# A change to a kernel

A Trainium2 kernel in Tile. Each change is traced through the code before it is run; then its result is given, and at the end why.

## The inputs

From the reference program:

~~~python
D_MODEL = 1024
BATCH = 1
SEQ = 256
DEPTH = 2
N_MIXERS = 3
D_FF = 2816
N_SUB = 3
EPS = 1e-6
A_HEADS = 8
A_DK = D_MODEL // A_HEADS
A_DV = D_MODEL // A_HEADS
A_CHUNK = 64
B_HEADS = 8
B_DH = D_MODEL // (2 * B_HEADS)
B_ROT = B_DH // 4
ROPE_THETA = 500000.0
Q_BLOCK = 128
C_WIDTH = 3
N_A = (DEPTH + 2) // N_MIXERS
N_B = (DEPTH + 1) // N_MIXERS
N_C = DEPTH // N_MIXERS
kernel_name = "hybrid_hgrn2_diffattn_shortconv_macaron"
_drawn_inputs = setup_inputs
def setup_inputs(seed: int = 0) -> dict:
    key = jax.random.key(seed)
    ks = jax.random.split(key, 24)
    D, F = D_MODEL, D_FF
    sD, sF = D ** -0.5, F ** -0.5
    n = jax.random.normal
    return {
        "x": n(ks[0], (BATCH, SEQ, D), jnp.float32),
        "c": n(ks[1], (BATCH, D), jnp.float32),
        "positions": (jnp.arange(SEQ, dtype=jnp.int32)[None, :]
                      + jax.random.randint(ks[2], (BATCH, 1), 0, 4096, dtype=jnp.int32)),
        "ada_w": n(ks[3], (DEPTH, D, 3 * N_SUB * D), jnp.float32) * (0.2 * sD),
        "ada_b": n(ks[4], (DEPTH, 3 * N_SUB * D), jnp.float32) * 0.02,
        "norm_g": 1.0 + 0.02 * n(ks[5], (DEPTH, N_SUB, D), jnp.float32),
        "ffn_wi": n(ks[6], (DEPTH, 2, D, 2 * F), jnp.float32) * sD,
        "ffn_wo": n(ks[7], (DEPTH, 2, F, D), jnp.float32) * sF,
        "a_w_in": n(ks[8], (N_A, D, 4 * D), jnp.float32) * sD,
        "a_w_out": n(ks[9], (N_A, D, D), jnp.float32) * sD,
        "a_lb": 0.5 * n(ks[10], (N_A, D), jnp.float32),
        "a_onorm": 1.0 + 0.02 * n(ks[11], (N_A, A_DV), jnp.float32),
        "b_w_in": n(ks[12], (N_B, D, 3 * D), jnp.float32) * sD,
        "b_w_out": n(ks[13], (N_B, D, D), jnp.float32) * sD,
        "b_qk_g": 1.0 + 0.02 * n(ks[14], (N_B, 2, B_DH), jnp.float32),
        "b_lam": 0.1 * n(ks[15], (N_B, 4, B_DH), jnp.float32),
        "b_subln": 1.0 + 0.02 * n(ks[16], (N_B, 2 * B_DH), jnp.float32),
        "c_w_in": n(ks[17], (N_C, D, 3 * D), jnp.float32) * sD,
        "c_conv": n(ks[18], (N_C, C_WIDTH, D), jnp.float32) * (C_WIDTH ** -0.5),
        "c_w_out": n(ks[19], (N_C, D, D), jnp.float32) * sD,
    }
def setup_inputs(seed=0):
    import zlib
    import numpy as np
    out = dict(_drawn_inputs(seed))
    spreads = {}
    factors = {'a_onorm': 4.413, 'b_qk_g': 5.2, 'b_subln': 6.059}
    for name, (base, spread) in spreads.items():
        noise = np.random.default_rng([zlib.crc32(name.encode()), seed]).standard_normal(out[name].shape)
        drawn = base * np.exp(spread * noise) if base else spread * noise
        out[name] = __import__('jax').numpy.asarray(drawn.astype(out[name].dtype))
    for name, factor in factors.items():
        out[name] = (out[name] * factor).astype(out[name].dtype)
    return out
~~~

## The kernel

This version passes the check below. Parts that the changes do not touch are left out, as marked.

~~~python
import math
from contextlib import ExitStack
import numpy as np
import concourse.bass as bass
import concourse.tile as tile
from concourse import mybir
from concourse._compat import with_exitstack
F32 = mybir.dt.float32
F32R = mybir.dt.float32r
I32 = mybir.dt.int32
U32 = mybir.dt.uint32
AF = mybir.ActivationFunctionType
ALU = mybir.AluOpType
AX = mybir.AxisListType
P = 128
S = 256
D = 1024
KD = D // P
F = 2816
KF = F // P
H = 8
NSUB = 6
EPS = 1e-6
LF_MIN = -40.0
NEG = -1.0e30
START = ((1, 0, 2), (0, 0, 2), None, None, (1, 2, 2), (0, 2, 2), None, (1, 4, 2), (0, 4, 2), None, (1, 6, 2), (0, 6, 1), (0, 7, 1))
LAG_H, LAG_A, LAG_Q, STAG = 0, 3, 1, 1
LAG_S, LAG_O, LAG_N, STAGA = 1, 1, 1, 1
LAMBDA_INIT = 0.8 - 0.6 * math.exp(-0.3 * 1)
ROT = 16
WO_K = ((0, 8), (8, 8), (16, 6))
DH = 64
B_ORDER = ((0, 1), (0, 0), (1, 1), (0, 2), (1, 0), (1, 2), (2, 1), (2, 0), (2, 2), (3, 1), (3, 0), (3, 2))
LEVELS = (4, 8, 16, 32, 64)
C_ID = 0
C_BONE = C_ID + P
C_PERM = C_BONE + P
C_MASK = C_PERM + P
C_INVF = C_MASK + 3 * P
C_SIGN = C_INVF + 1
C_HALF = C_SIGN + 1
C_KM = C_HALF + 2
C_M = C_KM + 4 * P
NCONST = C_M
NALL = C_M + 8 * P
def _constants():
    kc = np.zeros((P, NALL), np.float32)
    idx = np.arange(P)
    kc[:, C_ID:C_ID + P] = np.eye(P)
    def seg(m):
        a = np.zeros((P, P), np.float32)
        for t in range(P):
            b0 = t // (2 * m) * (2 * m)
            mid = b0 + m
            if t >= mid:
                a[mid:t + 1, t] = 1
            else:
                a[t + 1:mid, t] = 1
        return a
    a4 = seg(2)
    a4[:, idx % 4 < 2] *= -1
    mats = [a4] + [seg(m) for m in LEVELS]
    mats.append((idx[:, None] > idx[None, :]).astype(np.float32))
    mats.append((idx[:, None] <= idx[None, :]).astype(np.float32))
    for i, a in enumerate(mats):
        kc[:, C_M + i * P:C_M + (i + 1) * P] = a
    kc[:, C_BONE:C_BONE + P] = idx[:, None] // DH == idx[None, :] // DH
    inv = (np.float32(500000.0) ** (-np.arange(0, ROT, 2, dtype=np.float32) / np.float32(ROT))).astype(np.float32)
    for p in range(P):
        r = p % DH
        if r < ROT:
            partner = p + ROT // 2 if r < ROT // 2 else p - ROT // 2
            kc[partner, C_PERM + p] = 1
            kc[p, C_INVF] = inv[r % (ROT // 2)]
            kc[p, C_SIGN] = -1 if r < ROT // 2 else 1
    tri = np.where(idx[:, None] >= idx[None, :], 0, NEG).astype(np.float32)
    kc[:, C_MASK:C_MASK + P] = tri
    kc[:, C_MASK + 2 * P:C_MASK + 3 * P] = tri
    kc[:DH, C_HALF] = 1
    kc[DH:, C_HALF + 1] = 1
    s, t = idx[:, None], idx[None, :]
    def lev(m):
        return (s // (2 * m) == t // (2 * m)) & (s % (2 * m) < m) & (t % (2 * m) >= m)
    for i, m in enumerate(((s // 4 == t // 4) & (s <= t), lev(4), lev(8), lev(16) | lev(32) | lev(64))):
        kc[:, C_KM + i * P:C_KM + (i + 1) * P] = m
    return kc
V_NG = 0
V_AB = V_NG + NSUB * KD
V_LB = V_AB + NSUB * 3 * KD
V_ON = V_LB + KD
V_QG = V_ON + 1
V_KG = V_QG + 1
V_SL = V_KG + 1
NVEC = V_SL + 1
@with_exitstack
def trunk(ctx: ExitStack, tc, xT_in, c_in, vecs, positions, lam_in, kc_in, ada_w, ffn_wi, ffn_wo,
          a_w_in, a_w_out, b_w_in, b_w_out, out):
    nc = tc.nc
    const = ctx.enter_context(tc.tile_pool(name="const", bufs=1))
    raws = ctx.enter_context(tc.tile_pool(name="raws", bufs=3))
    whl = ctx.enter_context(tc.tile_pool(name="whl", bufs=3))
    tmp = ctx.enter_context(tc.tile_pool(name="tmp", bufs=3))
    small = ctx.enter_context(tc.tile_pool(name="small", bufs=4))
    ps = ctx.enter_context(tc.tile_pool(name="ps", bufs=4, space=bass.MemoryType.PSUM))
    def mm_tile():
        return ps.tile([P, 512], F32, name="mm", tag="mm", bufs=5)
    def aux_tile():
        return ps.tile([P, 512], F32, name="aux", tag="aux", bufs=3)
    V, A, PE = nc.vector, nc.scalar, nc.tensor
    cact = const.tile([P, D], F32, name="cact")
    crow = raws.tile([1, D], F32, name="crow", tag="raw")
    nc.sync.dma_start(out=crow, in_=c_in.rearrange("(o k) -> o k", o=1))
    vec = const.tile([P, NVEC], F32, name="vec")
    nc.sync.dma_start(out=vec, in_=vecs)
    xT = const.tile([P, KD, S], F32, name="xT")
    kc = const.tile([P, NCONST], F32, name="kc")
    ones = const.tile([P, P], F32, name="ones")
    V.memset(ones, 1.0)
    for i in range(0, D, 512):
        cb = aux_tile()
        PE.matmul(cb, ones[0:1, :], crow[:, i:i + 512], start=True, stop=True)
        A.activation(out=cact[:, i:i + 512], in_=cb, func=AF.Silu)
    eps_t = const.tile([P, 1], F32, name="eps_t")
    V.memset(eps_t, EPS)
    one_t = const.tile([P, 1], F32, name="one_t")
    V.memset(one_t, 1.0)
    halfpi = const.tile([P, 1], F32, name="halfpi")
    V.memset(halfpi, math.pi / 2)
    ident = kc[:, C_ID:C_ID + P]
    mseg = const.tile([P, 8 * P], F32R, name="mseg")
    def load_mseg():
        mraw = raws.tile([P, 8 * P], F32, name="mraw", tag="raw")
        nc.sync.dma_start(out=mraw, in_=kc_in[:, C_M:])
        A.activation(out=mseg, in_=mraw, func=AF.Copy)
    xh = const.tile([P, KD, S + 2], F32R, name="xh")
    xl = const.tile([P, KD, S + 2], F32R, name="xl")
    V.memset(xh[:, :, S:S + 2].bitcast(F32), 0.0)
    V.memset(xl[:, :, S:S + 2].bitcast(F32), 0.0)
    hx = const.tile([P, KD, 2, S], F32R, name="hx")
    hh, hl = hx[:, :, 0], hx[:, :, 1]
    rstd = const.tile([P, S], F32, name="rstd")
    ss = const.tile([P, S], F32, name="ss")
    mod_a = {}
    sums = {}
    class Ada:
        def __init__(self, s, w, d0, n):
            self.s, self.w, self.d0, self.n = s, w, d0, n
        def dma(self):
            l, j = divmod(self.s, 3)
            u, o = divmod(self.d0, 2)
            self.raw = raws.tile([P, self.n, D], F32, name="rawa", tag="raw")
            nc.sync.dma_start(out=self.raw, in_=ada_w[l, (j * 3 + self.w) * KD // 2 + u, :, o:o + self.n])
        def dots(self):
            if (self.s, self.w) not in sums:
                sums[self.s, self.w] = small.tile([P, KD], F32, name="sums", tag=f"sums{self.w}", bufs=2)
            for d in range(self.n):
                V.tensor_tensor_reduce(out=self.raw[:, d], in0=self.raw[:, d], in1=cact, scale=1.0, scalar=0.0, op0=ALU.mult,
                                       op1=ALU.add, accum_out=sums[self.s, self.w][:, self.d0 + d:self.d0 + d + 1])
        def prep(self):
            self.dots()
            if self.d0 + self.n == KD:
                finish(self.s, self.w, slice(0, KD))
    def finish(s, w, ds):
        def vecs_of(name):
            if (name, s) not in mod_a:
                mod_a[name, s] = small.tile([P, KD], F32, name=name, tag=name, bufs=2)
            return mod_a[name, s]
        m = vecs_of(f"mod{w}")
        sm = sums[s, w]
        bias = vec[:, V_AB + (s * 3 + w) * KD:V_AB + (s * 3 + w + 1) * KD]
        V.tensor_tensor(out=m[:, ds], in0=sm[:, ds], in1=bias[:, ds], op=ALU.add)
        if w == 1:
            a = vecs_of("mod_a")
            V.scalar_tensor_tensor(out=a[:, ds], in0=m[:, ds], scalar=1.0,
                                   in1=vec[:, V_NG + s * KD:V_NG + (s + 1) * KD][:, ds], op0=ALU.add, op1=ALU.mult)
        elif w == 2:
            g = vecs_of("mod_g")
            V.tensor_scalar(out=g[:, ds], in0=m[:, ds], scalar1=1.0, scalar2=1.0 if s % 3 == 1 else 0.5,
                            op0=ALU.add, op1=ALU.mult)
    items, pos_of = [], {}
    done_dma = [0]
    done_prep = [0]
    LD, LP = 4, 2
    class W:
        def __init__(self, src, K, N):
            self.src, self.K, self.N = src, K, N
        def dma(self, pool=None):
            self.raw = (pool or raws).tile([P, self.K, self.N], F32, name="raw", tag="raw")
            nc.sync.dma_start(out=self.raw, in_=self.src)
        def prep(self):
            self.hi = whl.tile([P, self.K, self.N], F32R, name="whi", tag="whi")
            self.lo = whl.tile([P, self.K, self.N], F32R, name="wlo", tag="wlo")
            h = self.K // 2
            for sl in (slice(0, h), slice(h, self.K)):
                A.activation(out=self.hi[:, sl], in_=self.raw[:, sl], func=AF.Copy)
                V.tensor_tensor(out=self.lo[:, sl], in0=self.raw[:, sl], in1=self.hi[:, sl].bitcast(F32), op=ALU.subtract)
    def ensure(i):
        for lim, done, what in ((LD, done_dma, "dma"), (LP, done_prep, "prep")):
            while done[0] <= min(i + lim, len(items) - 1):
                j = done[0]
                done[0] += 1
                if what == "prep":
                    while done_dma[0] <= j:
                        items[done_dma[0]].dma()
                        done_dma[0] += 1
                getattr(items[j], what)()
    def get(key):
        ensure(pos_of[key])
        return items[pos_of[key]]
    def plan():
        gate = [Ada(0, 2, k, 2) for k in range(0, KD, 2)]
        for s in range(NSUB):
            l, j = divmod(s, 3)
            ws = []
            if j != 1:
# ... lines 216 to 219 left out
                for d in range(4):
                    for kh, (k0, n) in enumerate(WO_K):
                        ws.append(((s, "wo", d, kh), W(ffn_wo[l, i, d][:, k0:k0 + n], n, 256)))
            elif l == 0:
# ... lines 224 to 243 left out
            if s == 0:
                for it in START:
                    if it is None:
                        pos_of[ws[0][0]] = len(items)
                        it = ws.pop(0)[1]
                    else:
                        it = Ada(0, *it)
                    items.append(it)
            for i, (key, w) in enumerate(ws):
                pos_of[key] = len(items)
                items.append(w)
# ... lines 255 to 258 left out
    plan()
    def scaled_chunk(s, d, squares=True):
        a = mod_a["mod_a", s][:, d:d + 1]
        A.activation(out=xh[:, d, :S], in_=xT[:, d], func=AF.Copy, scale=a)
        V.scalar_tensor_tensor(out=xl[:, d, :S], in0=xT[:, d], scalar=a, in1=xh[:, d, :S].bitcast(F32),
                               op0=ALU.mult, op1=ALU.subtract)
        if squares:
            square_chunk(d)
    def square_chunk(d):
        if d == 0:
            A.activation(out=ss, in_=xT[:, d], func=AF.Square)
        else:
            sq = tmp.tile([P, S], F32, name="sq", tag="sq", bufs=2)
            A.activation(out=sq, in_=xT[:, d], func=AF.Square)
            V.tensor_tensor(out=ss, in0=ss, in1=sq, op=ALU.add)
    def shift_cols(s, ds=slice(0, KD)):
        mv = mod_a["mod0", s].rearrange("p (k o) -> p k o", o=1)[:, ds]
        hc, lc = xh[:, ds, S:S + 1], xl[:, ds, S:S + 1]
        V.tensor_copy(out=hc, in_=mv)
        V.tensor_tensor(out=lc, in0=mv, in1=hc.bitcast(F32), op=ALU.subtract)
    def inv_rms(out_t, sum_ps, n, w=S):
        fact(out=out_t, in_=sum_ps, func=AF.Ln, scale=1.0 / n, bias=eps_t)
        fact(out=out_t, in_=out_t, func=AF.Exp, scale=-0.5)
    def finish_norm():
        pm = aux_tile()
        PE.matmul(pm[:, :S], ones, ss, start=True, stop=True)
        inv_rms(rstd, pm[:, :S], D)
    tab, users = [], []
    def table(name):
        with ExitStack() as es:
            for u in users:
                es.enter_context(tc.issue_after(u))
            ins = A.preload_act_table_set(name)
        tc.keep_in_program_order(ins)
        users.clear()
        tab[:] = [ins.ins]
    def fact(**kw):
        with tc.issue_after(tab[0]):
            users.append(A.activation(**kw).ins)
    def mm3(acc, w, k, c0, rh, rl, start, stop):
        wh, wl = w.hi[:, k, c0:c0 + P], w.lo[:, k, c0:c0 + P]
        PE.matmul(acc, wh, rh, start=start, stop=False)
        PE.matmul(acc, wh, rl, start=False, stop=False)
        PE.matmul(acc, wl, rh, start=False, stop=stop)
    def mm2(acc, w, k, c0, x2, start, stop):
        wh, wl = w.hi[:, k, c0:c0 + P], w.lo[:, k, c0:c0 + P]
        both = x2.rearrange("p a s -> p (a s)")
        if not stop:
            PE.matmul(acc, wh, both, start=start, stop=False)
        PE.matmul(acc[:, :S], wl, x2[:, 0], start=False, stop=False)
        if stop:
            PE.matmul(acc, wh, both, start=start, stop=True)
    def joined(acc):
        t = tmp.tile([P, S], F32, name="post", tag="post", bufs=6)
        A.activation(out=t, in_=acc[:, S:], func=AF.Copy)
        V.tensor_tensor(out=t, in0=acc[:, :S], in1=t, op=ALU.add)
        return t
    def in_two(w, c):
        acc = mm_tile()
        for k in range(KD):
            mm2(acc, w, k, c * P, hx[:, k], k == 0, k == KD - 1)
        return joined(acc), None
    def in_tile(w, c0, lo=0, hi=KD, acc=None):
        acc = acc if acc is not None else mm_tile()
        for k in range(lo, hi):
            mm3(acc[:, :S + 2], w, k, c0, xh[:, k, :], xl[:, k, :], k == 0, k == KD - 1)
        return acc
    def in_first(s, keys):
        todo = [(w, c * P) for w in (get(k) for k in keys) for c in range(2)]
        acc = [in_tile(w, c0, 0, KD - 1) for w, c0 in todo[:2]]
        finish_norm()
        acc += [in_tile(w, c0) for w, c0 in todo[2:]]
        for (w, c0), t in zip(todo[:2], acc):
            in_tile(w, c0, KD - 1, KD, t)
        res = [scaled(t) for t in acc]
        normed(s)
        return res
    def scaled(acc):
        c = small.tile([P, 1], F32, name="col", tag="col", bufs=8)
        V.tensor_copy(out=c, in_=acc[:, S:S + 1])
        t = tmp.tile([P, S], F32, name="post", tag="post", bufs=6)
        V.tensor_tensor(out=t, in0=acc[:, :S], in1=rstd, op=ALU.mult)
        return t, c
    def in_second(keys):
        return [scaled(in_tile(w, c * P)) for w in (get(k) for k in keys) for c in range(2)]
    def in_one(w, c, second=False):
        if second:
            return scaled(in_tile(w, c * P))
        acc = mm_tile()
        for k in range(KD):
            mm3(acc[:, :S], w, k, c * P, hh[:, k], hl[:, k], k == 0, k == KD - 1)
        return acc[:, :S], None
    def in_values(w, v):
        for t in range(2):
            tl = slice(t * P, (t + 1) * P)
            acc = mm_tile()
            for k in range(KD):
                xh_, xl_, wh, wl = hh[:, k, tl], hl[:, k, tl], w.hi[:, k], w.lo[:, k]
                PE.matmul(acc[:, :2 * P], xh_, wh, start=k == 0, stop=False)
                PE.matmul(acc[:, :2 * P], xl_, wh, start=False, stop=False)
                PE.matmul(acc[:, :2 * P], xh_, wl, start=False, stop=k == KD - 1)
            A.activation(out=v[:, t], in_=acc[:, :2 * P].rearrange("p (c b) -> p c b", b=P), func=AF.Copy)
            yield
    def in_rest(s, keys):
        return [in_two(w, c) for w in (get(k) for k in keys) for c in range(2)]
    def drive(filler, active):
        def turn():
            for th in list(active):
                if next(th, active) is active:
                    active.remove(th)
        for _ in filler:
            turn()
        while active:
            turn()
    def lag(n, gen):
        def run(*a):
            for _ in range(n):
                yield
            yield from gen(*a)
        return run
    def mixer_out(s, yh, yl, late):
# ... lines 380 to 382 left out
        for w, c0 in todo:
            acc.append(mm_tile())
            for k in range(H - 2):
                mm3(acc[-1][:, :S], w, k, c0, yh[k], yl[k], k == 0, False)
                if k == H // 2 - 2:
                    yield
# ... lines 389 to 392 left out
        for d in range(KD):
            if d < 4:
                for k in (H - 2, H - 1):
                    mm3(acc[d][:, :S], todo[d][0], k, todo[d][1], yh[k], yl[k], False, k == H - 1)
                residual(s, d, acc[d])
                continue
# ... lines 399 to 403 left out
    def normed(s):
        for d in range(KD):
            t = tmp.tile([P, S], F32, name="hn", tag="hn", bufs=3)
            V.scalar_tensor_tensor(out=t, in0=xT[:, d], scalar=mod_a["mod_a", s][:, d:d + 1], in1=rstd,
                                   op0=ALU.mult, op1=ALU.mult)
            b = mod_a["mod0", s][:, d:d + 1]
            A.activation(out=hh[:, d], in_=t, func=AF.Identity, bias=b)
            V.scalar_tensor_tensor(out=hl[:, d], in0=t, scalar=b, in1=hh[:, d].bitcast(F32),
                                   op0=ALU.add, op1=ALU.subtract)
    def act(out_, src, func, **kw):
        ap, col = src
        if col is not None:
            kw["bias"] = col
        (fact if func == AF.Silu else A.activation)(out=out_, in_=ap, func=func, **kw)
    def residual(s, d, acc):
        V.scalar_tensor_tensor(out=xT[:, d], in0=acc[:, :S], scalar=mod_a["mod_g", s][:, d:d + 1], in1=xT[:, d],
                               op0=ALU.mult, op1=ALU.add)
        if s + 1 < NSUB:
            scaled_chunk(s + 1, d)
        else:
            nc.sync.dma_start(out=out[d * P:(d + 1) * P, :], in_=xT[:, d])
    def split(hi, lo, src):
        A.activation(out=hi, in_=src, func=AF.Copy)
        V.tensor_tensor(out=lo, in0=src, in1=hi.bitcast(F32), op=ALU.subtract)
    def out_product(s, ws_of, K, y2):
# ... lines 429 to 441 left out
    def ffn(s, first=None):
        with tc.tile_pool(name=f"ffn{s}", bufs=1, reuse_waits="tile") as fp:
            a2 = []
            for f2 in range(KF // 2):
# ... lines 446 to 461 left out
                if s == 0 and f2 == 8:
                    next(angles, None)
                    table("silu_and_others")
                for c in range(2):
                    f = f2 * 2 + c
                    gs = tmp.tile([P, S], F32, name="gs", tag="gs")
                    act(gs, t[c], AF.Silu)
                    us = tmp.tile([P, S], F32, name="us", tag="us")
                    up, col = t[2 + c]
                    if col is None:
                        V.tensor_tensor(out=us, in0=up, in1=gs, op=ALU.mult)
                    else:
                        V.scalar_tensor_tensor(out=us, in0=up, scalar=col, in1=gs, op0=ALU.add, op1=ALU.mult)
                    a2.append(fp.tile([P, 2, S], F32R, name=f"a{f}"))
                    split(a2[-1][:, 0], a2[-1][:, 1], us)
            table("natural_log_exp_and_others")
            out_product(s, lambda dp: [get((s, "wo", dp, i)) for i in range(len(WO_K))], KF, a2)
    def hgrn2(s):
        with tc.tile_pool(name="hg", bufs=2, reuse_waits="tile") as hp, \
                tc.tile_pool(name="hgy", bufs=1, reuse_waits="tile") as yp:
            lb = yp.tile([P, KD], F32, name="lb")
            lb1 = yp.tile([P, KD], F32, name="lb1")
            e0 = yp.tile([P, KD], F32, name="e0")
            av = vec[:, V_LB:V_LB + KD]
            V.tensor_tensor(out=e0, in0=av, in1=av, op=ALU.subtract)
            fact(out=e0, in_=e0, func=AF.Exp)
            r0 = yp.tile([P, KD], F32, name="r0")
            V.reciprocal(r0, e0)
            V.tensor_tensor(out=e0, in0=e0, in1=r0, op=ALU.mult)
            V.tensor_tensor(out=lb, in0=e0, in1=e0, op=ALU.subtract)
            V.tensor_scalar(out=lb1, in0=lb, scalar1=-1.0, scalar2=1.0, op0=ALU.mult, op1=ALU.add)
            yh = [yp.tile([P, S], F32R, name=f"yh{h}") for h in range(H)]
            yl = [yp.tile([P, S], F32R, name=f"yl{h}") for h in range(H)]
            def t2(name, n=2 * S, bufs=2):
                return hp.tile([P, n], F32, name=name, tag=name, bufs=bufs)
            def decay(p, f, lf, k_):
                fact(out=lf, in_=f, func=AF.Exp, scale=-1.0)
                fact(out=lf, in_=lf, func=AF.Ln, bias=one_t)
                fact(out=f, in_=lf, func=AF.Exp, scale=-1.0)
                for c in range(2):
                    h = 2 * p + c
                    sl = slice(c * S, (c + 1) * S)
                    V.tensor_scalar(out=f[:, sl], in0=f[:, sl], scalar1=lb1[:, h:h + 1],
                                    scalar2=lb[:, h:h + 1], op0=ALU.mult, op1=ALU.add)
                fact(out=lf, in_=f, func=AF.Ln)
                V.tensor_scalar(out=k_, in0=f, scalar1=-1.0, scalar2=1.0, op0=ALU.mult, op1=ALU.add)
            def fill():
                for p in range(4):
                    pre = in_first(s, [(s, "in", 0, 1), (s, "in", 0, 0)]) if p == 0 else None
                    f, lf, k_ = t2("f", bufs=1), t2("lf", bufs=1), t2("k")
                    v = hp.tile([P, 2, 2, P], F32, name="v")
                    qg = t2("qg", 4 * S)
                    for st, key in ((1, "f"), (0, "q"), (3, "g")):
                        for c in range(2):
                            src, col = pre.pop(0) if pre else in_one(get((s, "in", p, st)), c, p == 0)
                            sl = slice(c * S, (c + 1) * S)
                            if key == "f":
                                if col is None:
                                    V.tensor_scalar(out=f[:, sl], in0=src, scalar1=LF_MIN, scalar2=None, op0=ALU.max)
                                else:
                                    V.tensor_scalar(out=f[:, sl], in0=src, scalar1=col, scalar2=LF_MIN,
                                                    op0=ALU.add, op1=ALU.max)
                                if c == 1:
                                    decay(p, f, lf, k_)
                            else:
                                o = {"q": qg[:, sl], "g": qg[:, 2 * S + c * S:2 * S + (c + 1) * S]}[key]
                                act(o, (src, col), AF.Copy if col is None else AF.Identity)
                            yield
                    yield from in_values(get((s, "in", p, 2)), v)
                    table("silu_and_others")
                    fact(out=qg, in_=qg, func=AF.Silu)
                    table("natural_log_exp_and_others")
                    for c in range(2):
                        sl = slice(c * S, (c + 1) * S)
                        active.append(lag(STAG * c, core)(2 * p + c, qg[:, sl], k_[:, sl], lf[:, sl], v[:, :, c],
                                           qg[:, 2 * S + c * S:2 * S + (c + 1) * S]))
                yield from mixer_out(s, yh, yl, active)
            def core(h, q, k_, lf, v, g):
                tp = aux_tile()
                for t in range(2):
                    PE.transpose(tp[:, t * P:(t + 1) * P], lf[:, t * P:(t + 1) * P], ident)
                lh = hp.tile([P, S], F32R, name="lh")
                ll = hp.tile([P, S], F32R, name="ll")
                split(lh, ll, tp[:, :S])
                for _ in range(LAG_S):
                    yield
                E = hp.tile([P, 8, 2, P], F32, name="E")
                for t in range(2):
                    ga = aux_tile()
                    gb = aux_tile()
                    tl = slice(t * P, (t + 1) * P)
                    m6 = 4 * P + 2 * P
                    PE.matmul(ga, lh[:, tl], mseg[:, :4 * P], start=True, stop=False)
                    PE.matmul(ga, ll[:, tl], mseg[:, :4 * P], start=False, stop=True)
                    PE.matmul(gb[:, :2 * P], lh[:, tl], mseg[:, 4 * P:m6], start=True, stop=False)
                    PE.matmul(gb[:, :2 * P], ll[:, tl], mseg[:, 4 * P:m6], start=False, stop=True)
                    mw = mseg[:, m6 + t * P:m6 + (t + 1) * P]
                    PE.matmul(gb[:, 2 * P:3 * P], lh[:, tl], mw, start=False, stop=False, skip_group_check=True)
                    PE.matmul(gb[:, 2 * P:3 * P], ll[:, tl], mw, start=False, stop=True, skip_group_check=True)
                    fact(out=E[:, 1:5, t, :], in_=ga.rearrange("p (a b) -> p a b", b=P), func=AF.Exp)
                    fact(out=E[:, 0, t, :], in_=ga[:, :P], func=AF.Exp, scale=-1.0)
                    fact(out=E[:, 5:8, t, :], in_=gb[:, :3 * P].rearrange("p (a b) -> p a b", b=P), func=AF.Exp)
                    yield
                q2, k2 = q.rearrange("p (a b) -> p a b", b=P), k_.rearrange("p (a b) -> p a b", b=P)
                V.tensor_tensor(out=E[:, 0], in0=E[:, 0], in1=k2, op=ALU.mult)
                V.tensor_tensor(out=E[:, 1], in0=E[:, 1], in1=q2, op=ALU.mult)
                for i, m in enumerate(LEVELS):
                    ev = E[:, 2 + i].rearrange("p a b -> p (a b)").rearrange("p (n u m) -> p n u m", u=2, m=m)
                    qv = q.rearrange("p (n u m) -> p n u m", u=2, m=m)
                    kv = k_.rearrange("p (n u m) -> p n u m", u=2, m=m)
                    V.tensor_tensor(out=ev[:, :, 1], in0=ev[:, :, 1], in1=qv[:, :, 1], op=ALU.mult)
                    V.tensor_tensor(out=ev[:, :, 0], in0=ev[:, :, 0], in1=kv[:, :, 0], op=ALU.mult)
                V.tensor_tensor(out=E[:, 7, 0], in0=E[:, 7, 0], in1=k2[:, 0], op=ALU.mult)
                V.tensor_tensor(out=E[:, 7, 1], in0=E[:, 7, 1], in1=q2[:, 1], op=ALU.mult)
                for _ in range(LAG_H):
                    yield
                att = hp.tile([P, 2, P], F32, name="att")
                nc.gpsimd.memset(att, 0.0)
                pa, pb = aux_tile(), aux_tile()
                for li in range(4):
                    pp = pa if li < 2 else pb
                    o0 = (li % 2) * S
                    for t in range(2):
                        kk = E[:, 0, t] if li == 0 else E[:, 1 + li, t]
                        qq = E[:, 1, t] if li == 0 else E[:, 1 + li, t]
                        PE.matmul(pp[:, o0 + t * P:o0 + (t + 1) * P], kk, qq, start=True, stop=True)
                for t in range(2):
                    o0 = S + t * P
                    PE.matmul(pb[0:64, o0 + 64:o0 + 128], E[:, 6, t, 0:64], E[:, 6, t, 64:128], start=True, stop=True)
                    for b in (0, 64):
                        PE.matmul(pb[b:b + 32, o0 + b + 32:o0 + b + 64], E[:, 5, t, b:b + 32],
                                  E[:, 5, t, b + 32:b + 64], start=True, stop=True, tile_position=(0, b))
                for li in range(4):
                    pp = pa if li < 2 else pb
                    mask = kc[:, C_KM + li * P:C_KM + (li + 1) * P].bitcast(U32)
                    V.copy_predicated(att, mask.rearrange("p (o b) -> p o b", o=1).broadcast_to([P, 2, P]), pp[:, (li % 2) * S:(li % 2 + 1) * S].rearrange("p (a b) -> p a b", b=P))
                po = aux_tile()
                px = po[:, S:S + P]
                PE.matmul(px, E[:, 7, 0], E[:, 7, 1], start=True, stop=True)
                ax = hp.tile([P, P], F32, name="ax")
                A.activation(out=ax, in_=px, func=AF.Copy)
                for _ in range(LAG_O):
                    yield
                PE.matmul(po[:, :P], v[:, 0], att[:, 0], start=True, stop=True)
                PE.matmul(po[:, P:S], v[:, 0], ax, start=True, stop=False)
                PE.matmul(po[:, P:S], v[:, 1], att[:, 1], start=False, stop=True)
                sq = tmp.tile([P, S], F32, name="sqo", tag="gs")
                A.activation(out=sq, in_=po[:, :S], func=AF.Square)
                for _ in range(LAG_N):
                    yield
                pn = aux_tile()
                PE.matmul(pn[:, :S], ones, sq, start=True, stop=True)
                rs = tmp.tile([P, S], F32, name="rso", tag="us")
                inv_rms(rs, pn[:, :S], P)
                V.scalar_tensor_tensor(out=rs, in0=po[:, :S], scalar=vec[:, V_ON:V_ON + 1], in1=rs,
                                       op0=ALU.mult, op1=ALU.mult)
                V.tensor_tensor(out=rs, in0=rs, in1=g, op=ALU.mult)
                split(yh[h], yl[h], rs)
            active = []
            drive(fill(), active)
    def rope_tables():
        n = [0]
        def t(dt=F32):
            n[0] += 1
            return tmp.tile([P, S], dt, name="rt", tag="us" if n[0] % 2 else "gs")
        pi = t(I32)
        nc.sync.dma_start(out=pi, in_=positions.partition_broadcast(P))
        ang = tmp.tile([P, S], F32, name="ang", tag="hn", bufs=3)
        kk = tmp.tile([P, S], F32, name="kk", tag="hn", bufs=3)
        V.tensor_copy(out=ang, in_=pi)
        V.tensor_scalar(out=ang, in0=ang, scalar1=kc[:, C_INVF:C_INVF + 1], scalar2=None, op0=ALU.mult)
        magic = float(np.float32(1.5 * 2 ** 23))
        V.tensor_scalar(out=kk, in0=ang, scalar1=1.0 / (2 * math.pi), scalar2=magic, op0=ALU.mult, op1=ALU.add)
        V.tensor_scalar(out=kk, in0=kk, scalar1=-magic, scalar2=None, op0=ALU.add)
        rest = 2 * math.pi
        for i in range(7):
            part = rest
            if i < 6:
                e = math.floor(math.log2(rest))
                q = 2.0 ** (e - 5)
                part = math.floor(rest / q) * q
                rest -= part
            V.scalar_tensor_tensor(out=ang, in0=kk, scalar=-part, in1=ang, op0=ALU.mult, op1=ALU.add)
        pif = float(np.nextafter(np.float32(math.pi), np.float32(0)))
        V.tensor_scalar(out=ang, in0=ang, scalar1=pif, scalar2=-pif, op0=ALU.min, op1=ALU.max)
        yield
        table("trig_and_small")
        sn = const.tile([P, S], F32, name="sn")
        cs = const.tile([P, S], F32, name="cs")
        fact(out=sn, in_=ang, func=AF.Sin)
        V.tensor_scalar(out=sn, in0=sn, scalar1=kc[:, C_SIGN:C_SIGN + 1], scalar2=None, op0=ALU.mult)
        fact(out=cs, in_=ang, func=AF.Abs)
        fact(out=cs, in_=cs, func=AF.Sin, scale=-1.0, bias=halfpi)
        rope[:] = cs, sn
    def diff_attention(s):
        with tc.tile_pool(name="at", bufs=2, reuse_waits="tile") as hp, \
                tc.tile_pool(name="aty", bufs=1, reuse_waits="tile") as yp:
            cs, sn = rope
            lp = yp.tile([P, 4, DH], F32, name="lp")
            nc.sync.dma_start(out=lp, in_=lam_in.partition_broadcast(P))
            pr = yp.tile([P, 2, DH], F32, name="pr")
            lv = lp.rearrange("p (a b) d -> p a b d", b=2)
            V.tensor_tensor(out=pr, in0=lv[:, :, 0], in1=lv[:, :, 1], op=ALU.mult)
            dots = yp.tile([P, 2], F32, name="dots")
            V.tensor_reduce(out=dots, in_=pr, axis=AX.X, op=ALU.add)
            fact(out=dots, in_=dots, func=AF.Exp)
            nlam = yp.tile([P, 1], F32, name="nlam")
            V.scalar_tensor_tensor(out=nlam, in0=dots[:, 1:2], scalar=-LAMBDA_INIT, in1=dots[:, 0:1],
                                   op0=ALU.add, op1=ALU.subtract)
            slg = yp.tile([P, 1], F32, name="slg")
            V.tensor_scalar(out=slg, in0=vec[:, V_SL:V_SL + 1], scalar1=1.0 - LAMBDA_INIT, scalar2=None, op0=ALU.mult)
            yh = [yp.tile([P, S], F32R, name=f"byh{h}") for h in range(H)]
            yl = [yp.tile([P, S], F32R, name=f"byl{h}") for h in range(H)]
            scale = DH ** -0.5
            def fill():
                pre = in_first(s, [(s, "in", 0, 1), (s, "in", 0, 0)])
                rs = [{} for _ in range(4)]
                for n, (p, st) in enumerate(B_ORDER):
                    r = rs[p]
                    if st == 2:
                        r["v"] = hp.tile([P, 2, 2, P], F32, name="bv")
                        yield from in_values(get((s, "in", p, 2)), r["v"])
                        for c in range(2):
                            active.append(lag(STAGA * c, core)(2 * p + c, r, c))
                        continue
                    for c in range(2):
                        src = pre.pop(0) if pre else in_one(get((s, "in", p, st)), c, n == 2)
                        active.append(prep_qk(src, r, "k" if st else "q", c))
                        yield
                yield from mixer_out(s, yh, yl, active)
            def prep_qk(src, r, key, c):
                t = hp.tile([P, S], F32, name="t" + key, tag="t" + key, bufs=2)
                gcol = vec[:, (V_QG if key == "q" else V_KG):(V_QG if key == "q" else V_KG) + 1]
                sq = tmp.tile([P, S], F32, name="bsq", tag="gs")
                act(sq, src, AF.Square)
                ap, col = src
                if col is None:
                    A.activation(out=t, in_=ap, func=AF.Copy, scale=gcol)
                else:
                    V.tensor_scalar(out=t, in0=ap, scalar1=col, scalar2=gcol, op0=ALU.add, op1=ALU.mult)
                for _ in range(LAG_Q):
                    yield
                pp = aux_tile()
                PE.matmul(pp[:, S:], kc[:, C_BONE:C_BONE + P], sq, start=True, stop=True)
                PE.matmul(pp[:, :S], kc[:, C_PERM:C_PERM + P], t, start=True, stop=True)
                rs = tmp.tile([P, S], F32, name="brs", tag="us")
                inv_rms(rs, pp[:, S:], DH)
                u = hp.tile([P, S], F32, name="u" + key)
                V.tensor_tensor(out=u, in0=pp[:, :S], in1=sn, op=ALU.mult)
                V.tensor_tensor(out=t, in0=t, in1=cs, op=ALU.mult)
                V.tensor_tensor(out=u, in0=u, in1=t, op=ALU.add)
                if key == "q":
                    o = hp.tile([P, S], F32, name="bq", bufs=4)
                    V.tensor_tensor(out=o, in0=u, in1=rs, op=ALU.mult)
                    r["q", c] = o
                else:
                    V.tensor_tensor(out=u, in0=u, in1=rs, op=ALU.mult)
                    for b in range(2):
                        z = hp.tile([P, S], F32, name=f"kz{b}", bufs=4)
                        A.activation(out=z, in_=u, func=AF.Copy, scale=kc[:, C_HALF + b:C_HALF + b + 1])
                        r["k", c, b] = z
            def core(h, r, c):
                q, v = r["q", c], r["v"][:, :, c]
                segs = ((0, P, 0), (P, 2 * P, 1))
                sc = hp.tile([P, 2, 3 * P], F32, name="sc")
                mx = small.tile([P, 4], F32, name="mx", tag="mx")
                sm = small.tile([P, 4], F32, name="sm", tag="sm")
                for b in range(2):
                    pt = aux_tile()
                    kz = r["k", c, b]
                    PE.matmul(pt[:, :P], q[:, :P], kz[:, :P], start=True, stop=True)
                    PE.matmul(pt[:, P:3 * P], q[:, P:], kz, start=True, stop=True)
                    for o, n, i in segs:
                        V.tensor_tensor_reduce(out=sc[:, b, o:o + n], in0=pt[:, o:o + n],
                                               in1=kc[:, C_MASK + o:C_MASK + o + n], scale=1.0, scalar=-3.0e38,
                                               op0=ALU.add, op1=ALU.max, accum_out=mx[:, 2 * i + b:2 * i + b + 1])
                V.tensor_scalar(out=mx, in0=mx, scalar1=-scale, scalar2=None, op0=ALU.mult)
                for b in range(2):
                    for o, n, i in segs:
                        j = 2 * i + b
                        fact(out=sc[:, b, o:o + n], in_=sc[:, b, o:o + n], func=AF.Exp, scale=scale,
                                     bias=mx[:, j:j + 1], accum_out=sm[:, j:j + 1])
                V.reciprocal(sm, sm)
                sv = sm.rearrange("p (i b) -> p i b", b=2)
                V.tensor_scalar(out=sv[:, :, 1], in0=sv[:, :, 1], scalar1=nlam, scalar2=None, op0=ALU.mult)
                for o, n, i in segs:
                    A.activation(out=sc[:, 1, o:o + n], in_=sc[:, 1, o:o + n], func=AF.Copy, scale=sm[:, 2 * i + 1:2 * i + 2])
                    V.scalar_tensor_tensor(out=sc[:, 0, o:o + n], in0=sc[:, 0, o:o + n], scalar=sm[:, 2 * i:2 * i + 1],
                                           in1=sc[:, 1, o:o + n], op0=ALU.mult, op1=ALU.add)
                for _ in range(LAG_A):
                    yield
                tp = aux_tile()
                for i in range(3):
                    PE.transpose(tp[:, i * P:(i + 1) * P], sc[:, 0, i * P:(i + 1) * P], ident)
                aT = hp.tile([P, 3, P], F32, name="aT")
                A.activation(out=aT.rearrange("p a b -> p (a b)"), in_=tp[:, :3 * P], func=AF.Copy)
                yield
                po = aux_tile()
                PE.matmul(po[:, :P], v[:, 0], aT[:, 0], start=True, stop=True)
                PE.matmul(po[:, P:S], v[:, 0], aT[:, 1], start=True, stop=False)
                PE.matmul(po[:, P:S], v[:, 1], aT[:, 2], start=False, stop=True)
                sq = tmp.tile([P, S], F32, name="asq", tag="gs")
                A.activation(out=sq, in_=po[:, :S], func=AF.Square)
                yield
                pn = aux_tile()
                PE.matmul(pn[:, :S], ones, sq, start=True, stop=True)
                rs = tmp.tile([P, S], F32, name="ars", tag="us")
                inv_rms(rs, pn[:, :S], P)
                V.scalar_tensor_tensor(out=rs, in0=po[:, :S], scalar=slg, in1=rs, op0=ALU.mult, op1=ALU.mult)
                split(yh[h], yl[h], rs)
            active = []
            drive(fill(), active)
    def start():
        table("natural_log_exp_and_others")
        with tc.tile_pool(name="st", bufs=4, reuse_waits="tile") as st:
            xs = st.tile([P, KD, S + 2], F32, name="xs", bufs=1)
# ... lines 778 to 781 left out
            todo = [(w, c * P) for w in units for c in range(2)]
            pm = aux_tile()
            acc = [mm_tile() if i < 5 else aux_tile() for i in range(8)]
            def load(to):
                while done_dma[0] <= to:
                    it = items[done_dma[0]]
                    it.dma(st) if it in units else it.dma()
                    if done_dma[0] == 0:
                        for i in range(2):
                            nc.sync.dma_start(out=xT[:, 4 * i:4 * i + 4], in_=xv[:, 4 * i:4 * i + 4])
                    done_dma[0] += 1
            def squares():
                for k in range(KD):
                    sq = tmp.tile([P, S], F32, name="sq", tag="sq", bufs=2)
                    A.activation(out=sq, in_=xT[:, k], func=AF.Square)
                    PE.matmul(pm[:, :S], ones, sq, start=k == 0, stop=k == KD - 1)
                inv_rms(rstd, pm[:, :S], D)
            seen, kdone = [], [0]
            def products(w, k):
                for (u, c0), t in zip(todo, acc):
                    if u is w:
                        PE.matmul(t[:, :S + 2], w.raw[:, k, c0:c0 + P], xs[:, k], start=k == 0, stop=k == KD - 1)
            for i, it in enumerate(items[:n0]):
                load(i + LD)
                if it in units:
# ... lines 807 to 810 left out
                it.dots()
                ds = slice(it.d0, it.d0 + it.n)
                finish(0, it.w, ds)
                if it.w == 1:
# ... lines 815 to 838 left out
def kernel(**inputs):
# ... lines 840 to 843 left out
    def cols(a):
        return np.ascontiguousarray(a.reshape(-1, P).T)
    kc = _constants()
# ... lines 847 to 858 left out
    def units(w):
        w = w.reshape(*w.shape[:-2], w.shape[-2] // P, P, w.shape[-1] // 256, 256)
        return np.ascontiguousarray(np.moveaxis(w, -2, -4).swapaxes(-2, -3))
# ... lines 862 to 867 left out
    args = [nc.dram_tensor(n, a.shape, mybir.dt.from_np(a.dtype), kind="ExternalInput").ap() for n, a in arrays.items()]
    args.append(nc.dram_tensor("out_0_dram", (D, S), F32, kind="ExternalOutput").ap())
# ... lines 870 to 875 left out
~~~

## The check

Each version is built for the chip and then run in the instruction-level simulator with its race detector on. The run must end, and the outputs must be finite and agree with the reference within bounds. A version can fail by a data race, a semaphore race, a deadlock, NaN or inf, wrong values, a read of memory that it has not written, or a refusal by the build. The simulator fills memory that was never written with NaN and refuses most reads of bytes that still belong to an earlier tile. Tile gives a tile its slot at its first write; tiles of one tag take their slots in the order in which the code first writes them, while other ready work may be reordered; a deadlock over slots is found when the kernel is built.

## Change 1, to the kernel above

~~~diff
--- before.py
+++ after.py
@@ -578,19 +578,22 @@
                 att = hp.tile([P, 2, P], F32, name="att")
                 nc.gpsimd.memset(att, 0.0)
                 pa, pb = aux_tile(), aux_tile()
+                def block(out_, j, kk, qq):
+                    PE.matmul(out_[32 * j:32 * j + 32], kk, qq, start=True, stop=True, tile_position=(0, 32 * j))
                 for li in range(4):
                     pp = pa if li < 2 else pb
-                    o0 = (li % 2) * S
                     for t in range(2):
-                        kk = E[:, 0, t] if li == 0 else E[:, 1 + li, t]
-                        qq = E[:, 1, t] if li == 0 else E[:, 1 + li, t]
-                        PE.matmul(pp[:, o0 + t * P:o0 + (t + 1) * P], kk, qq, start=True, stop=True)
-                for t in range(2):
-                    o0 = S + t * P
-                    PE.matmul(pb[0:64, o0 + 64:o0 + 128], E[:, 6, t, 0:64], E[:, 6, t, 64:128], start=True, stop=True)
-                    for b in (0, 64):
-                        PE.matmul(pb[b:b + 32, o0 + b + 32:o0 + b + 64], E[:, 5, t, b:b + 32],
-                                  E[:, 5, t, b + 32:b + 64], start=True, stop=True, tile_position=(0, b))
+                        o0 = (li % 2) * S + t * P
+                        if li == 3:
+                            for j in range(2):
+                                block(pb[:, o0 + 64:o0 + 128], j, E[:, 6, t, 32 * j:32 * j + 32], E[:, 6, t, 64:])
+                            for j in (2, 0):
+                                b = slice(32 * j + 32, 32 * j + 64)
+                                block(pb[:, o0 + 32 * j + 32:o0 + 32 * j + 64], j, E[:, 5, t, 32 * j:32 * j + 32], E[:, 5, t, b])
+                        for j in range(4):
+                            b = slice(32 * j, 32 * j + 32)
+                            kk = E[:, 0, t, b] if li == 0 else E[:, 1 + li, t, b]
+                            block(pp[:, o0 + 32 * j:o0 + 32 * j + 32], j, kk, E[:, 1 + li, t, b])
                 for li in range(4):
                     pp = pa if li < 2 else pb
                     mask = kc[:, C_KM + li * P:C_KM + (li + 1) * P].bitcast(U32)
@@ -602,20 +605,25 @@
                 A.activation(out=ax, in_=px, func=AF.Copy)
                 for _ in range(LAG_O):
                     yield
-                PE.matmul(po[:, :P], v[:, 0], att[:, 0], start=True, stop=True)
-                PE.matmul(po[:, P:S], v[:, 0], ax, start=True, stop=False)
-                PE.matmul(po[:, P:S], v[:, 1], att[:, 1], start=False, stop=True)
+                PE.matmul(po[:, :P], att[:, 0], v[:, 0], start=True, stop=True)
+                PE.matmul(po[:, P:S], ax, v[:, 0], start=True, stop=False)
+                PE.matmul(po[:, P:S], att[:, 1], v[:, 1], start=False, stop=True)
                 sq = tmp.tile([P, S], F32, name="sqo", tag="gs")
                 A.activation(out=sq, in_=po[:, :S], func=AF.Square)
+                so = hp.tile([P, 2], F32, name="so")
+                V.tensor_reduce(out=so, in_=sq.rearrange("p (a d) -> p a d", d=P), axis=AX.X, op=ALU.add)
+                inv_rms(so, so, P)
+                on = tmp.tile([P, S], F32, name="on", tag="us")
+                for t in range(2):
+                    A.activation(out=on[:, t * P:(t + 1) * P], in_=po[:, t * P:(t + 1) * P], func=AF.Copy, scale=so[:, t:t + 1])
                 for _ in range(LAG_N):
                     yield
                 pn = aux_tile()
-                PE.matmul(pn[:, :S], ones, sq, start=True, stop=True)
-                rs = tmp.tile([P, S], F32, name="rso", tag="us")
-                inv_rms(rs, pn[:, :S], P)
-                V.scalar_tensor_tensor(out=rs, in0=po[:, :S], scalar=vec[:, V_ON:V_ON + 1], in1=rs,
+                for t in range(2):
+                    PE.transpose(pn[:, t * P:(t + 1) * P], on[:, t * P:(t + 1) * P], ident)
+                rs = tmp.tile([P, S], F32, name="rso", tag="gs")
+                V.scalar_tensor_tensor(out=rs, in0=pn[:, :S], scalar=vec[:, V_ON:V_ON + 1], in1=g,
                                        op0=ALU.mult, op1=ALU.mult)
-                V.tensor_tensor(out=rs, in0=rs, in1=g, op=ALU.mult)
                 split(yh[h], yl[h], rs)
             active = []
             drive(fill(), active)
~~~

### Trace

1. The diff, hunk by hunk.
- Hunk 1: the full 128×128 score matmuls into `pa`, `pb` (tag "aux", bufs=3) become 32-partition blocks through `block`, with `tile_position=(0, 32 * j)`. The level-32 and level-64 blocks move ahead of the `li == 3` diagonal blocks. Reads: `E[:, 0..6]`.
- Hunk 2a: the three `po` matmuls swap operands, so `po` becomes token × value-dim.
- Hunk 2b: new `so` ([P, 2], pool `hp`), a `tensor_reduce`, `inv_rms(so, so, P)`, and new `on` (tag "us").
- Hunk 2c: `pn` takes two transposes of `on`. `rs` moves from tag "us" to tag "gs". One multiply is dropped.

2. Which PSUM bytes do the blocks write? Each writes partitions `32j:32j+32`. For `li = 0, t = 0`, `o0 = 0`: j=0 writes partitions 0-31 × columns 0-31, and j=3 writes 96-127 × 96-127. For `li = 1, t = 1`, `o0 = 384`: the same four diagonal blocks in columns 384-511 of `pa`. For `li = 3, t = 1`, `o0 = 384` of `pb`, in tile-relative columns:
- level 64 writes partitions 0-63 × columns 64-127;
- level 32 writes partitions 64-95 × 96-127 and 0-31 × 32-63;
- the diagonals add four blocks.

Per 128×128 tile, levels 0-2 now write 4 of 16 blocks. Level 3 writes 4 + 2 + 4 = 10 of 16. The old loop wrote all 16 in every tile.

3. Are the matmuls legal and their values right? `kk` is [128, 32], so M = 32, and the column position 0/32/64/96 equals the output's start partition. The Trainium skill, "TensorE: Matmul & The Clock Gate", requires that match. `qq` was `E[:, 1, t]` for `li == 0` and `E[:, 1 + li, t]` otherwise, and the new `E[:, 1 + li, t, b]` gives both. Every block has `start=True, stop=True`, which clears written-bits and leaves data alone. No group is open on `pa` or `pb`. The regions are disjoint, so the new order overwrites nothing.

4. Do the masks select only written blocks? The first mask lies in 4×4 groups. `lev(4)`, `lev(8)` and `lev(16)` need `s // (2 * m) == t // (2 * m)` with 2m ≤ 32, which is inside a diagonal block. `lev(32)` selects s 0-31 × t 32-63 and s 64-95 × t 96-127. `lev(64)` selects s 0-63 × t 64-127. All the selected elements are written, and `nc.gpsimd.memset(att, 0.0)` supplies the rest of `att`.

5. What does the consumer read? The unchanged line is `V.copy_predicated(att, mask..., pp[:, (li % 2) * S:(li % 2 + 1) * S].rearrange(...))`. Its source operand is 128 partitions × 256 columns, whatever the mask holds. For `li = 0` it names `pa[:, 0:256]`, including partitions 0-31 × columns 32-127 and partitions 32-127 × columns 0-31. No line writes those bytes under the name `pa`: `aux_tile()` only allocates, no memset touches PSUM, and the only writers are the blocks of step 2. The removed full matmuls were what covered them.

6. What do those bytes hold? For head 0 the "aux" tiles in `core` run `tp`, `ga`, `gb`, `ga`, `gb`, then `pa`, `pb`, with three slots. Earlier still, `cb` was written across all 512 columns on 128 partitions. `pa` therefore takes a bank that an earlier tile has written. The last `ga` is written whole by `PE.matmul(ga, lh[:, tl], mseg[:, :4 * P], ...)`, `gb` in columns 0-383, and `tp` in 0-255. Whichever slot `pa` receives, 12 of 16 blocks per tile in columns 0-255 still belong to an earlier tile. The check refuses a read of such bytes. The refusal concerns the read, and the mask only gates the write into `att`. This occurs on the first `copy_predicated` of head 0, on every schedule.

7. Does the tag "aux" rotation change? The sequence of `aux_tile()` calls and the yields is the same. `po` was read after `pn` was written. Now its last readers are the two `on` copies, before the `LAG_N` yield, so `po` frees sooner. `pn` is read once, by the final `scalar_tensor_tensor`. This removes the wait of `po`'s release for `pn`.

8. Do "gs" and "us" (3 slots each) deadlock? Heads 2p and 2p+1 run one turn apart. With A leading and B following, the "gs" order is `sq`A, `rs`A, `sq`B, `rs`B. `sq` is last read by the `tensor_reduce` in its own turn, and `rs` by `split` in its own turn, so neither is held across a yield. `on` on "us" lives across one yield: `on`A is read by its transposes one turn later, before `on`B is written. In `mixer_out` the printed part calls `residual`, which uses tag "sq" only; lines 380-382, 389-392 and 399-403 are left out. The printed lines show no cycle, so the build is expected to finish.

9. Is the new output path right? `matmul(po[:, :P], att[:, 0], v[:, 0])` contracts over source tokens: out[t, d] = Σ att[s, t]·v[s, d], and `v[:, 0]` is [128, 128]. The second group opens with `start=True` after the first has closed and accumulates `att[:, 1]` in the same columns 128-255. `px` in columns 256-383 was copied to `ax` earlier. `sq` is written whole by the Square. The reduce over `d=P` fills both columns of `so`, and `inv_rms` runs in place in SBUF with the [P, 1] bias `eps_t`. `so[:, t:t + 1]` is a per-partition scale over tokens, which now sit on partitions. The fp32 transposes with `ident` fill `pn[:, :S]` as value-dim × token, matching `vec[:, V_ON]` and `g`. The last op has one PSUM input, `pn`. ScalarE alone reads `po` now. These check out, and `so` costs a few bytes of space.

10. Weighing. The arithmetic is equivalent, the operands are legal, and steps 7 and 8 found no slot cycle. One fault remains, and it does not depend on schedule. The full-width `copy_predicated` source covers off-diagonal blocks of `pa` and `pb` that the new blocks never write, in banks that earlier "aux" tiles filled. NaN is unlikely, since earlier "aux" tiles filled those banks. The version could pass only if the simulator checks ownership on selected elements alone, a point on which the Trainium skill does not say anything. The forecast is a refused read of stale PSUM at the first `copy_predicated` in `hgrn2`.

Verdict before the run: it reads memory that it has not written, or goes out of bounds (chance of passing: 14 in 100).

### Result

The version read memory that it had not written, or went out of bounds.

~~~text
RuntimeError: Attempt to read data for psum tensor aux_2574 (id: 77) accessed memory that's potentially conflicting with
  - aux_2510 (line 108, id: 73)
~~~

## Trying a fix

Steps 5 and 6 found it: `aux_2574` (id 77) is the score tile, likely `pa`, read by `copy_predicated`; `aux_2510` (id 73) is an earlier "aux" tile still owning unwritten blocks. `pb` has the same gap. A repair must write both tiles whole before the blocks.

~~~diff
--- before.py
+++ after.py
@@ -579,4 +579,6 @@
                 nc.gpsimd.memset(att, 0.0)
                 pa, pb = aux_tile(), aux_tile()
+                V.memset(pa, 0.0)
+                V.memset(pb, 0.0)
                 def block(out_, j, kk, qq):
                     PE.matmul(out_[32 * j:32 * j + 32], kk, qq, start=True, stop=True, tile_position=(0, 32 * j))
~~~

Two memsets write all 128 partitions × 512 columns of `pa` and `pb`, so the four masked reads meet only their own bytes. Each later block overwrites with `start=True`. VectorE now makes the first write, in unchanged tag order, and waits only on readers earlier in the code, so a slot cycle is unlikely. No space is added. The remaining risk is a fault in the token-major output path, which the refused read came before. Chance of passing: 87 in 100.

The patched version passed the check.

The pass confirms the cause and, with it, the output path that the refused read had hidden; the patched version was not run on a chip. Every source byte is now written first, which ends the refused read. The masks select none of the bytes that only the memsets write, so `att` gets the same values, and the patch likely only quiets the check. "A repair must write both tiles whole" is too strong, since narrowing each `copy_predicated` to written blocks would also serve. Given up: each block waits for its tile's memset, and the memset for the slot.

## Why change 1 failed

The rule that decides the case is stated with the check: most reads of bytes that still belong to an earlier tile are refused, this one included. The result shows that the mask on `V.copy_predicated` does not narrow that read. Before the change, the full matmuls into `pp[:, o0 + t * P:o0 + (t + 1) * P]` wrote every element that it names.

Likely only the checker objects: the Trainium skill, "PSUM — Partial Sum Buffer", states that unwritten bytes keep their old data and stay readable, and the masks select none of them.

The trace in hindsight. Step 5 decided it, by setting the full-width `copy_predicated` source against the coverage counted in step 2; the counts of 4 and 10 of 16 hold on recount. The result settles the doubt of step 10: ownership is checked on the whole source operand, not on selected elements alone. It also settles step 8, which rested partly on left-out lines of `mixer_out`: the build finished without a slot deadlock. The patched version keeps the output path of step 9 unchanged and passed.

Step 6 lists head 0's tiles alone. With `STAG` at 1, head 1's `ga` and `gb` for `t = 0` come between head 0's last `gb` and its `pa`. The conclusion stands, because those tiles too are written by matmuls across columns 0-255. Its placing of the failure at head 0's first `copy_predicated` is likely, but the message does not name the instruction.

To carry over. When the writes to a tile are cut down, as here from full matmuls to blocks, compare the written partitions × columns with the whole source access pattern of every later reader. A mask on `copy_predicated` does not narrow the read that the simulator checks.
